# A change to a kernel

A Trainium2 kernel in raw Bass. Each change is traced through the code before it is run; then its result is given, and at the end why.

## The inputs

From the reference program:

~~~python
D_MODEL = 1024
BATCH = 1
SEQ = 1024
DEPTH = 1
DEC_BATCH = 8
DEC_SEQ = 8
PAST_LEN = 8192
PAGE_SIZE = 128
EPS = 1e-6
CONV_W = 4
LRU_WIDTH = D_MODEL
LRU_BLOCKS = 16
LRU_BLOCK = LRU_WIDTH // LRU_BLOCKS
LRU_C = 8.0
GLA_HEADS = 4
GLA_DK = D_MODEL // (2 * GLA_HEADS)
GLA_DV = D_MODEL // GLA_HEADS
GLA_RANK = 16
GLA_TAU = 16.0
GLA_CHUNK = 64
SSD_HEADS = 16
SSD_HEADDIM = D_MODEL // SSD_HEADS
SSD_WIDTH = SSD_HEADS * SSD_HEADDIM
SSD_GROUPS = 2
SSD_STATE = 64
SSD_CHUNK = 64
SSD_CONV_CH = SSD_WIDTH + 2 * SSD_GROUPS * SSD_STATE
MEM_TOKENS = 256
XA_HEADS = 4
XA_HD = D_MODEL // XA_HEADS
D_FF = 256 * (-(-(8 * D_MODEL) // (3 * 256)))
N_BRANCH = 3
IN_SIZES = (LRU_WIDTH, LRU_WIDTH,
            GLA_HEADS * GLA_DK, GLA_HEADS * GLA_DK, GLA_HEADS * GLA_DV, GLA_HEADS * GLA_DV, GLA_RANK,
            SSD_WIDTH, SSD_CONV_CH, SSD_HEADS,
            N_BRANCH * D_MODEL)
N_IN = sum(IN_SIZES)
kernel_name = 'hybrid_lru_gla_ssd_decoder_step'
~~~

The reference program's inputs, by name, type and shape:

~~~text
x_prompt: float32 [1, 1024, 1024]
x_sample: float32 [8, 8, 1024]
mem_prompt: float32 [1, 256, 1024]
state_lru_h: float32 [1, 8, 1024]
state_lru_conv: float32 [1, 8, 3, 1024]
state_gla_S: float32 [1, 8, 4, 128, 256]
state_ssd_h: float32 [1, 8, 16, 64, 64]
state_ssd_conv: float32 [1, 8, 3, 1280]
cache_mem_k: float32 [1, 8, 256, 4, 256]
cache_mem_v: float32 [1, 8, 256, 4, 256]
norm_mix: float32 [1, 1024]
w_in: float32 [1, 1024, 10528]
lru_conv_w: float32 [1, 4, 1024]
lru_conv_b: float32 [1, 1024]
lru_wa: float32 [1, 16, 64, 64]
lru_ba: float32 [1, 1024]
lru_wx: float32 [1, 16, 64, 64]
lru_bx: float32 [1, 1024]
lru_lambda: float32 [1, 1024]
w_lru_out: float32 [1, 1024, 1024]
gla_w_alpha: float32 [1, 16, 512]
gla_b_alpha: float32 [1, 512]
gla_norm: float32 [1, 256]
w_gla_out: float32 [1, 1024, 1024]
ssd_conv_w: float32 [1, 4, 1280]
ssd_conv_b: float32 [1, 1280]
ssd_dt_bias: float32 [1, 16]
ssd_a_log: float32 [1, 16]
ssd_d: float32 [1, 16]
ssd_norm: float32 [1, 1024]
w_ssd_out: float32 [1, 1024, 1024]
w_mix_out: float32 [1, 1024, 1024]
norm_xattn: float32 [1, 1024]
norm_mem: float32 [1, 1024]
w_xq: float32 [1, 1024, 1024]
w_xk: float32 [1, 1024, 1024]
w_xv: float32 [1, 1024, 1024]
w_xo: float32 [1, 1024, 1024]
norm_ffn: float32 [1, 1024]
w_ffn_gate: float32 [1, 1024, 2816]
w_ffn_up: float32 [1, 1024, 2816]
w_ffn_down: float32 [1, 2816, 1024]
norm_final: float32 [1024]
~~~

## The kernel

This version passes the check below. Parts that the changes do not touch are left out, as marked.

~~~python
from contextlib import ExitStack
import concourse.bass as bass
from concourse import mybir
F32 = mybir.dt.float32
F32R = mybir.dt.float32r
ALU = mybir.AluOpType
ACT = mybir.ActivationFunctionType
AX_X = mybir.AxisListType.X
P = 128
D = 1024
DT = D // P
LP = 1024
# ... lines 13 to 15 left out
T = LP + TS
TT = LP // P
GROUPS = [(0, 384), (384, 384), (768, 320)]
# ... lines 19 to 22 left out
SH, HD, NS = 16, 64, 64
# ... lines 24 to 74 left out
for _q in range(2 * TT):
    OWN_BANK |= {f"sy{_q}:{_i}": _i for _i in range(3)} | {f"ss{_q}:{_i}": 3 + _i for _i in range(2)}
# ... lines 77 to 83 left out
OWN_BANK |= {"po": 4, f"ss{2 * TT}:0": 3, f"ss{2 * TT + 1}:0": 4, f"sy{2 * TT}:0": 0, f"sy{2 * TT + 1}:0": 1}
# ... lines 85 to 91 left out
def plan():
# ... lines 93 to 103 left out
    def banks(name, n=len(GROUPS)):
        jobs.extend(f"{name}:{g}" for g in range(n))
    def use(tiles, *names, n=len(GROUPS)):
        for name in names:
            banks(name, n)
# ... lines 109 to 111 left out
    for c in range(TT + 1):
        if c == 2:
            jobs.extend(["pk0", "pk1"])
        banks(f"xt{c}", 2)
    def out_jobs(b, name):
        for t in range(DT):
# ... lines 118 to 120 left out
            if b == 2:
                if t == 0:
                    banks("mt0", 2)
                    banks("mt1", 2)
# ... lines 125 to 128 left out
    for t in range(DT):
# ... lines 130 to 133 left out
        banks(f"lr{t}")
        banks(f"li{t}")
# ... lines 136 to 138 left out
    banks("lt", 2)
    out_jobs(0, "lru_out")
    for h in range(GH):
        banks(f"ga{h}")
# ... lines 143 to 147 left out
        banks(f"gt{h}")
# ... lines 149 to 162 left out
    for t in range(CT):
        use([("in", C_XBC + t * P)], f"sx{t}")
        if t:
            banks(f"st{t - 1}")
    for t in range(DT):
        use([("in", C_Z + t * P)], f"sz{t}")
        banks(f"zt{t - 1}" if t else "qt")
    banks(f"zt{DT - 1}")
# ... lines 171 to 177 stand in the diff
        gap(("q", q, 1))
    jobs.extend(["po", "si0"])
    for b in range(NB):
        jobs.extend([f"ub{b}"] + ([f"si{b + 1}"] if b + 1 < NB else []) + [f"uc{b}"])
        gap(("s", b))
    q = 2 * TT
    banks(f"ss{q}", 1)
    banks(f"ss{q + 1}", 1)
    banks(f"sy{q}", 1)
    banks(f"sy{q + 1}", 1)
# ... lines 188 to 190 left out
    for t in range(DT):
        use([("mix", t * P)], f"mx{t}")
        if t == DT - 1:
            banks("vt0", 2)
        memory(f"mx{t}")
        if t in (1, 3):
            banks(f"kt{t // 2}", 2)
    for t in range(DT):
        use([("xq", t * P)], f"xq{t}")
        memory(f"xq{t}")
        if t == 4:
            banks("vt1", 2)
    banks("xs0", 2)
    for c in range(TT):
        banks(f"xp{c}", 2)
        if c < PAIRS:
            banks(f"sk{2 * c}", 4)
        if c + 1 < TT:
            banks(f"xs{c + 1}", 2)
        if 1 <= c <= PAIRS:
            banks(f"sp{c - 1}", 1)
        if c < PAIRS:
            banks(f"sk{2 * c + 1}", 4)
        if 1 <= c <= PAIRS:
            banks(f"so{c - 1}", 1)
        banks(f"xv{c}", 2)
        if 1 <= c <= PAIRS:
            banks(f"sw{c - 1}", 1)
# ... lines 219 to 227 left out
    for g in range(len(GROUPS)):
        for t in range(DT):
            jobs.append(f"fd{FC - 1}_{t}:{g}")
            if (g, t) in LAST:
                banks(f"yt{LAST[g, t]}", 2)
    for c in range(GROUPS[-1][0] // P, TT + 1):
        banks(f"yt{c}", 2)
# ... lines 235 to 244 left out
STEP = {name: n + 1 for n, name in enumerate(("eps", "sc", "nb", "dt_raw", "dt_done", "h_zero", "dab", "cz"))}
STEP |= {name: n + 1 for n, name in enumerate(("lam_exp", "dt_exp", "yi", "mem_std"))}
# ... lines 247 to 250 left out
def build(nc, ins, outs):
    I, O = ins, outs
    ctx = ExitStack()
    with ctx:
        def sb(name, shape, dt=F32):
            return ctx.enter_context(nc.sbuf_tensor(name, shape, dt))
        def sem(name):
            return ctx.enter_context(nc.semaphore(name))
# ... lines 259 to 292 left out
        WK = sb("WK", [P, 8 * WT])
# ... lines 294 to 314 left out
        ST = sb("ST", [P, 48])
# ... lines 316 to 318 left out
        PM = ctx.enter_context(nc.psum_tensor("PM", [P, 2, 512], F32))
        DTK = wk(7, 288).rearrange("p (s c h) -> p s c h", s=2, c=TT + 1)
        H_ssd = wk(7, 512, 288)
        CBM = wk(7, 256, 800)
        DBC = wk(7, SH, 1056)
        DTB, ALOG = wk(7, SH, 1072), wk(7, SH, 1088)
        DAB = wk(6, 128, D)
        CZ = wk(6, 512).rearrange("p (b t) -> p b t", b=NB)
# ... lines 327 to 332 stand in the diff
            return wk(4, 32, D + 48 * (c % 2))
        def WJ(c):
            return wk(4, 16, D + 48 * (c % 2) + 32)
        def EL(c):
            return wk(4, 16, D + 96 + 16 * (c % 2)) if c < TT else wk(3, 128, D)
        def YZ(q):
            return wk(4, 512, q % 2 * 512)[0:P if q < 2 * TT else TS]
# ... lines 340 to 347 left out
        def XDT(q):
            c, g = divmod(q, 2)
            if g == 0 and c < TT:
                return Yhf[:, 0:4, c * P:(c + 1) * P].rearrange("p k (a d) -> p k a d", a=2)
            if g == 0:
                return Yhf[0:TS, :, LP:T].rearrange("p (k a) d -> p k a d", a=2)
            return pairs(wk(5, 512)) if c < TT else pairs(wk(1, 512)[0:TS])
        def XW(q):
            c, g = divmod(q, 2)
            if g == 0:
                return Yhf[:, 4:8, c * P:(c + 1) * P]
            return wk(5, 512, 512).rearrange("p (k w) -> p k w", k=4)
# ... lines 360 to 382 left out
        def first_token(b):
            return LP + LS * min(b, 4)
        def own(b):
            return LP + LS * b - first_token(b)
# ... lines 387 to 461 left out
        def ready(eng, name):
            i, n = JOB[name]
            eng.wait_ge(ps_ready[i], n + 1)
        def read(eng, name):
            i, n = JOB[name]
            eng.wait_ge(ps_free[i], n + 1)
        def free_bank(eng, name):
            i, n = JOB[name]
            if n:
                eng.wait_ge(ps_free[i], n)
# ... lines 472 to 490 left out
        def bank(name):
            return PS[:, JOB[name][0]]
        def done(ins, name):
            ins.then_inc(ps_ready[JOB[name][0]], 1)
        def freed(ins, name):
            ins.then_inc(ps_free[JOB[name][0]], 1)
        n_stores = [0]
        sems = {}
        def S(name):
            if name not in sems:
                sems[name] = sem(name)
            return sems[name]
# ... lines 503 to 518 left out
        def seqs(ap):
            return ap[:, LP:T].rearrange("p (b l) -> p b l", b=NB)
        def bc(ap, n):
            return ap.unsqueeze(2).broadcast_to([ap.shape[0], ap.shape[1], n])
# ... lines 523 to 626 left out
        def _(pool):
# ... lines 628 to 656 left out
            link(pool.memset(rmask[:, 0:LP].rearrange("p (a c) -> p a c", c=GCH)[:, :, 0:1], 0.0))
# ... lines 658 to 674 left out
            def weight_x(q, part=None):
# ... lines 676 to 679 left out
                def per_head(ap):
                    ap = ap[0:n, 8 * g:8 * g + 8].rearrange("p (k a) -> p k a", a=2)
                    return ap.unsqueeze(3).broadcast_to([n, 4, 2, HD])
# ... lines 683 to 685 left out
                if part != "skip" and c < TT:
                    if q >= 2:
                        ready(pool, f"sy{q - 2}:0")
                    pool.tensor_tensor(XW(q).rearrange("p k (a d) -> p k a d", a=2), x, per_head(WJ(c)), ALU.mult)
# ... lines 690 to 699 left out
            for q in range(2, 2 * TT):
                weight_x(q)
                if q % 3 == 2 and q > 2:
                    split_to(w0 + (q - 5) // 3 + SLOTS + 1)
            q = 2 * TT
            ready(pool, f"sy{q - 1}:0")
            weight_x(q, "state")
# ... lines 707 to 712 stand in the diff
            weight_x(q + 1, "skip")
            split_to(W_UNITS)
            pool.wait_ge(S("nrm_sq"), NSQ + 1)
            for m in range(NP * UNITS):
                u, i = divmod(m, NP)
                first, second = raw(u, 0), raw(u, 1)
# ... lines 719 to 740 left out
        def _(pe):
            def project_group(name, w, g, Rh, Rl, last=True):
                t0, n = GROUPS[g]
                free_bank(pe, f"{name}:{g}")
# ... lines 745 to 749 left out
                if last:
                    done(mm, f"{name}:{g}")
            def first_group(name, first, end):
                t0, n = GROUPS[0]
                w = ("lx0", "lg0").index(name)
                if first == 0:
                    pe.wait_ge(w_split, w + 1)
                    pe.wait_ge(masks, NMASK)
                    free_bank(pe, f"{name}:0")
# ... lines 759 to 765 left out
                if end == 3 * DT:
                    done(mm, f"{name}:0")
            def fill(gap):
                for name, t, g, first, end in GAPS[gap]:
                    w = FIRST_W["in", C_GATE + int(name[2]) * D + t * P]
                    t0, n = GROUPS[g]
                    if first == 0:
                        pe.wait_ge(w_split, w + 1)
                        free_bank(pe, f"{name}:{g}")
# ... lines 775 to 778 left out
                    if end == 3 * DT:
                        done(mm, f"{name}:{g}")
# ... lines 781 to 784 left out
            def project_by_tile(names, w, by_tile, between={}):
                pe.wait_ge(w_split, w + 2)
                for name in names:
                    for g in range(len(GROUPS)):
                        free_bank(pe, f"{name}:{g}")
                for k in range(DT):
# ... lines 791 to 793 left out
                    for j, name in enumerate(names):
                        for i, (L, R) in enumerate(((Wh, Hh), (Wh, Hl), (Wl, Hh))):
                            for g, (t0, n) in enumerate(GROUPS):
# ... lines 797 to 799 left out
                                if k == DT - 1 and i == 2:
                                    done(mm, f"{name}:{g}")
            def project_memory(behind, Rh, Rl):
# ... lines 803 to 809 left out
                free_bank(pe, name)
# ... lines 811 to 814 left out
                done(mm, name)
            def project_tokens(name, w, Ah=Hh, Al=Hl):
                pe.wait_ge(w_split, w + 2)
                slots = slice(w % SLOTS, w % SLOTS + 2) if w % SLOTS < SLOTS - 1 else slice(0, SLOTS, SLOTS - 1)
                for c in range(TT + 1):
                    n = P if c < TT else TS
                    if c % 2 == 0:
                        free_bank(pe, f"{name}:{c // 2}")
# ... lines 823 to 828 left out
                    if c % 2 or c == TT:
                        done(mm, f"{name}:{c // 2}")
            def turn(out, in_, n):
                return pe.transpose(out, in_, ident[0:n, 0:n])
            def turn_tile(name, src):
                for c in range(TT + 1):
                    n = P if c < TT else TS
                    if c % 4 == 0:
                        free_bank(pe, f"{name}:{c // 4}")
                    mm = turn(bank(f"{name}:{c // 4}")[0:n, (c % 4) * P:(c % 4 + 1) * P], src[:, c * P:c * P + n], P)
                    if c % 4 == 3 or c == TT:
                        done(mm, f"{name}:{c // 4}")
            def fp32_all(name, lhsT, rhs):
                for g, (t0, n) in enumerate(GROUPS):
                    free_bank(pe, f"{name}:{g}")
                    done(pe.matmul(bank(f"{name}:{g}")[:, 0:n], lhsT, rhs[:, t0:t0 + n], start=True, stop=True),
# ... lines 845 to 857 left out
            def turn_memory(i):
                name = f"mt{i}"
                pe.wait_ge(S("mem_scaled"), 2)
                for k in range(DT):
                    if k % 4 == 0:
                        free_bank(pe, f"{name}:{k // 4}")
                    mm = turn(bank(f"{name}:{k // 4}")[:, k % 4 * P:(k % 4 + 1) * P], MR[:, i, k * P:(k + 1) * P], P)
                    if k % 4 == 3:
                        done(mm, f"{name}:{k // 4}")
            def turn_vectors():
# ... lines 868 to 870 left out
                done(mm, "pk0")
                for k in range(CT):
                    mm = turn(bank("pk1")[:, k * QROW:(k + 1) * QROW], WK[0:QROW, WT + k * P:WT + (k + 1) * P], QROW)
                done(mm, "pk1")
            pe.wait_ge(masks, 2)
            for c in range(TT + 1):
# ... lines 877 to 880 left out
                for k in range(DT):
                    if k % 4 == 0:
                        free_bank(pe, f"xt{c}:{k // 4}")
                    mm = turn(bank(f"xt{c}:{k // 4}")[:, (k % 4) * P:(k % 4) * P + n],
                              wk(5 + c % 2)[0:n, k * P:(k + 1) * P], n)
                    if k % 4 == 3:
                        done(mm, f"xt{c}:{k // 4}")
# ... lines 888 to 910 left out
            for k in range(DT):
                if k % 4 == 0:
                    free_bank(pe, f"lt:{k // 4}")
                mm = turn(bank(f"lt:{k // 4}")[0:36, (k % 4) * P:(k % 4 + 1) * P], CB[:, k, :], P)
                if k % 4 == 3:
                    done(mm, f"lt:{k // 4}")
# ... lines 917 to 924 left out
            def turn_last(h):
# ... lines 926 to 928 left out
                for v in range(2):
                    mm = turn(PM[:, 1, v * P:v * P + TS], YA[0:TS, 2 * h + 1, 256 + v * P:256 + (v + 1) * P], TS)
                mm.then_inc(S("ot"), 1)
            log_gates(0)
            for h in range(GH):
# ... lines 934 to 952 left out
                def turn_o(c):
# ... lines 954 to 958 left out
                    for v in range(2):
                        mm = turn(PM[:, 1, v * P:v * P + n],
# ... lines 961 to 964 left out
                def scores(c):
                    n = P if c < TT else TS
                    cols = slice(c * P, c * P + n)
                    name = f"go{h}_{c}:1"
                    free_bank(pe, name)
                    done(pe.matmul(bank(name)[0:n, 0:n], KT[:, cols], QT[:, cols], start=True, stop=True), name)
                def outer(c):
                    if h or c:
                        pe.wait_ge(S("s_upd"), 16 * h + c)
                    pe.matmul(PM[:, 0, 0:256], KEt[0:64, c, :], V[0:64, c, :], start=True, stop=True).then_inc(S("ds"), 1)
                    name = f"go{h}_{c}:2"
                    free_bank(pe, name)
                    done(pe.matmul(bank(name)[:, 0:256], KEt[64:128, c, :], V[64:128, c, :], start=True, stop=True), name)
                scores(0)
                outer(0)
                for c in range(TT):
# ... lines 981 to 985 left out
                    free_bank(pe, f"{name}:0")
# ... lines 987 to 995 left out
                    done(pe.matmul(out[64:128, 0:DV], QT[:, c * P + 64:c * P + 128], St(2 * c + 1), start=False, stop=True,
# ... lines 997 to 1003 left out
                for p in range(NB // 2):
                    fill((h, TT, p))
                    pe.wait_ge(S("s_upd"), 16 * h + TT + 2 * p)
                    if p == 0:
                        free_bank(pe, f"{name}:2")
                    for b in (2 * p, 2 * p + 1):
                        mm = pe.matmul(PM[:, 0, 0:256] if b % 2 == 0 else bank(f"{name}:2")[:, 0:256], KEm[:, b, :],
# ... lines 1011 to 1013 left out
                        else:
                            done(mm, f"{name}:2")
                    if p == 0:
                        read(pe, f"{name}:1")
                        free_bank(pe, f"{name}:0")
                        pe.matmul(bank(f"{name}:0")[0:n, 0:DV], att(c)[0:n, 0:n], V[0:n, c, :], start=True, stop=False,
                                  skip_group_check=True)
                    for b in (2 * p, 2 * p + 1):
# ... lines 1022 to 1026 left out
                        else:
                            done(mm, f"{name}:0")
# ... lines 1029 to 1035 left out
            bT, cT = wk(0), wk(1)
            b_tok = wk(2).rearrange("p (c n) -> p c n", c=TT + 1)
            pe.wait_ge(S("dt_in"), 80)
            free_bank(pe, "dtt")
# ... lines 1040 to 1042 left out
            done(mm, "dtt")
            for t in range(CT):
                project(f"sx{t}", FIRST_W["in", C_XBC + t * P], Hh, Hl)
                if t:
                    pe.wait_ge(S("s_act"), t)
                    turn_tile(f"st{t - 1}", wk(4) if t - 1 < DT else bT)
            for t in range(DT + 1):
# ... lines 1050 to 1054 left out
                else:
                    pe.wait_ge(S("sconv"), CT)
                    for k in range(CT):
                        if k % 4 == 0:
                            free_bank(pe, f"qt:{k // 4}")
                        mm = turn(bank(f"qt:{k // 4}")[0:27, (k % 4) * P:(k % 4 + 1) * P], CQ[:, k, :], P)
                        if k % 4 == 3 or k == CT - 1:
                            done(mm, f"qt:{k // 4}")
            def sums(c):
                n = P if c < TT else TS
                cols = slice(c * P, c * P + n)
                le, gt = (m_le, m_gt) if c < TT else (s_le, s_gt)
                da = DTK[0:n, 1, c, :]
                if c == 0:
                    pe.wait_ge(S("s_act"), CT)
                    pe.wait_ge(S("dve_step"), STEP["dt_done"])
                    read(pe, f"st{CT - 2}:2")
                else:
                    pe.wait_ge(S("sc_exp"), c)
                    pe.wait_ge(S("cbm"), c)
                def c_dot_b(g):
                    return pe.matmul(PM[0:n, 0, 160 + g * P:160 + g * P + n], bT[64 * g:64 * g + 64, cols],
                                     cT[64 * g:64 * g + 64, cols], start=True, stop=True)
                c_dot_b(0)
                pe.matmul(PM[0:n, 0, 0:16], le[:], da, start=True, stop=True)
                pe.matmul(PM[0:n, 0, 16:32], gt[:], da, start=True, stop=True)
                if c < TT:
                    pe.matmul(PM[:, 0, 32:48], ones[:], da, start=True, stop=True).then_inc(S("cb0"), 1)
                else:
                    pe.wait_ge(S("dve_step"), STEP["dab"])
                    pe.matmul(PM[:, 0, 32:160], ones[0:n], DAB[0:n], start=True, stop=True)\
# ... lines 1086 to 1088 left out
            def decays(q):
# ... lines 1090 to 1094 left out
                for i in range(8 // m):
                    free_bank(pe, f"{name}:{i}")
                    done(pe.matmul(bank(f"{name}:{i}")[0:n].rearrange("p (h i) -> p h i", i=n), gt[:],
                                   RM(q)[:, i * m:(i + 1) * m], start=True, stop=True), f"{name}:{i}")
            def products(q):
                c, g = divmod(q, 2)
                n = P if c < TT else TS
                cols = slice(c * P, c * P + n)
                name = f"sy{q}"
# ... lines 1104 to 1119 stand in the diff
                                   start=True, stop=True)
                done(mm, f"{name}:0")
            def turn_y(q):
                n = P if q < 2 * TT else TS
                pe.wait_ge(S("y_norm"), q + 1)
                if q:
                    pe.wait_ge(S("sy_lo"), q)
                for k in range(4):
                    mm = turn(PM[:, 1, k * P:k * P + n], YZ(q)[:, k * P:(k + 1) * P], n)
# ... lines 1129 to 1143 left out
            read(pe, f"sy{2 * TT - 1}:2")
            free_bank(pe, "po")
            for k in range(4):
                mm = turn(bank("po")[:, k * P:(k + 1) * P], H_ssd[:, k * P:(k + 1) * P], P)
            done(mm, "po")
            pe.wait_ge(S("dve_step"), STEP["cz"])
            pe.wait_ge(S("sc_exp"), TT + 1)
# ... lines 1151 to 1153 left out
            def turn_state(b):
                name = f"si{b}"
                pe.wait_ge(S(f"h_in{b % 2}"), 16 * 2 * (b // 2 + 1))
                free_bank(pe, name)
                for k in range(4):
                    mm = turn(bank(name)[:, k * P:(k + 1) * P], wk(0, P, b % 2 * 512 + k * P), P)
                done(mm, name)
            turn_state(0)
            for b in range(NB):
                name = f"ub{b}"
                pe.wait_ge(S("bm"), b + 1)
                free_bank(pe, name)
# ... lines 1166 to 1168 left out
                done(mm, name)
# ... lines 1170 to 1172 left out
                for g in range(2):
                    mm = pe.matmul(PM[0:TS, g, :], CZ[64 * g:64 * g + 64, b, :],
# ... lines 1175 to 1178 left out
                free_bank(pe, name)
                for k in range(4):
                    mm = turn(bank(name)[:, k * P:(k + 1) * P], wk(2, P, b % 2 * 512 + k * P), P)
                done(mm, name)
                fill(("s", b))
            q = 2 * TT
            pe.wait_ge(S("act_step"), STEP["yi"])
# ... lines 1186 to 1194 left out
            def turn_kv(name, src, last):
                read(pe, f"{last}:0")
                for m in range(2):
                    free_bank(pe, f"{name}:{m}")
                    for t in range(4):
                        mm = turn(bank(f"{name}:{m}")[:, t * P:(t + 1) * P], src[:, t, m * P:(m + 1) * P], P)
                    done(mm, f"{name}:{m}")
            for t in range(DT):
                name, w = f"mx{t}", FIRST_W["mix", t * P]
                pe.wait_ge(w_split, w + 1)
                if t == 0:
                    for g in range(3):
                        free_bank(pe, f"mx0:{g}")
# ... lines 1208 to 1213 left out
                for g in range(3):
# ... lines 1215 to 1222 left out
                    done(mm, f"{name}:{g}")
# ... lines 1224 to 1228 left out
            def sum_norm(i, parts):
                for part in parts:
# ... lines 1231 to 1234 left out
                    pe.matmul(PM[:, part % 2, 0:n], ones[:], SQ[i][:, t0:t0 + n], start=True, stop=True)\
# ... lines 1236 to 1244 left out
            def scores(c):
# ... lines 1246 to 1248 left out
                for h in range(XH):
                    if h % 2 == 0:
                        free_bank(pe, f"{name}:{h // 2}")
# ... lines 1252 to 1255 left out
                    if h % 2:
                        done(mm, f"{name}:{h // 2}")
            def turn_probs(c):
# ... lines 1259 to 1261 left out
                for k in range(DT):
                    if k % 4 == 0:
                        free_bank(pe, f"{name}:{k // 4}")
                    mm = turn(bank(f"{name}:{k // 4}")[:, k % 4 * P:k % 4 * P + n], Pr(c)[0:n, k * P:(k + 1) * P], n)
                    if k % 4 == 3:
                        done(mm, f"{name}:{k // 4}")
            def attend(c):
                name = f"xv{c}"
                for k in range(DT):
                    if k % 4 == 0:
                        read(pe, f"xp{c}:{k // 4}")
                        free_bank(pe, f"{name}:{k // 4}")
# ... lines 1274 to 1277 left out
                    if k % 4 == 3:
                        done(mm, f"{name}:{k // 4}")
            def turn_keys(b):
                i, n = KV_AT["k", b]
                pe.wait_ge(S(f"kv_in{i}"), n)
                for h in range(XH):
                    name = f"sk{b}:{h}"
                    free_bank(pe, name)
# ... lines 1286 to 1289 left out
                    done(mm, name)
            def sample_scores(b):
# ... lines 1292 to 1296 left out
                for k in range(2):
                    for h in range(XH):
                        mm = pe.matmul(PM[32 * h:32 * h + 32, b // 2 % 2, b % 2 * M:(b % 2 + 1) * M],
# ... lines 1300 to 1302 left out
            def turn_sample_probs(j):
                name = f"sp{j}:0"
                pe.wait_ge(S("sp_p"), j + 1)
                free_bank(pe, name)
                for i in range(4):
                    mm = turn(bank(name)[:, i * P:(i + 1) * P], Ps[:, i * P:(i + 1) * P], P)
                done(mm, name)
            def sample_attend(j):
                name = f"so{j}:0"
                read(pe, f"sp{j}:0")
                free_bank(pe, name)
# ... lines 1314 to 1321 left out
                done(mm, name)
# ... lines 1323 to 1417 left out
        def _(act):
# ... lines 1419 to 1543 left out
            def roots_x(c):
# ... lines 1545 to 1547 left out
                if c == 0:
                    act.wait_ge(S("dve_step"), STEP["eps"])
# ... lines 1550 to 1560 left out
            act.activation(LAM[:, 0], LAM[:, 0], ACT.Exp, scale=-1.0).then_inc(S("act_step"), 1)
# ... lines 1562 to 1581 left out
            for t in range(DT):
# ... lines 1583 to 1587 left out
                if t == 0:
                    act.wait_ge(S("dve_step"), STEP["sc"])
# ... lines 1590 to 1638 left out
            for h in range(GH):
# ... lines 1640 to 1645 left out
                act.wait_ge(S("dve_step"), STEP["nb"])
# ... lines 1647 to 1654 left out
                link(act.activation(A[0], A[0], ACT.Exp, scale=-1.0))
# ... lines 1656 to 1660 left out
                act.activation(A[2], A[1], ACT.Exp, scale=-1.0 / 16)
                act.activation(A[3], A[1], ACT.Exp, scale=1.0 / 16).then_inc(S("gl_exp"), 1)
                act.wait_ge(S("gl_d"), h + 1)
                act.activation(A[0], A[0], ACT.Exp, scale=-1.0 / 16).then_inc(S("gl_ed"), 1)
# ... lines 1665 to 1692 left out
                for c in range(TT + 1):
# ... lines 1694 to 1714 left out
                    st = ST[0:n, 24 + q % 2:25 + q % 2]
                    link(act.activation(on(c)[0:n], bank(f"{name}:0")[0:n, 0:DV], ACT.Square, accum_out=st))
                    act.activation(st, st, ACT.Sqrt, bias=EPSC[0:n], scale=1.0 / DV).then_inc(S("g_std"), 1)
# ... lines 1718 to 1731 left out
            act.wait_ge(S("dve_step"), STEP["dt_raw"])
            act.activation(DT1, DTK[:, 0].rearrange("p c h -> p (c h)"), ACT.Relu)
            act.activation(ALOG, ALOG, ACT.Exp)
            link(act.activation(DT0, DTK[:, 0].rearrange("p c h -> p (c h)"), ACT.Abs))
            act.activation(DT0, DT0, ACT.Exp, scale=-1.0).then_inc(S("act_step"), 1)
# ... lines 1737 to 1740 left out
            xin_p = xin[:, 0:HIST + LP]
            xin_s = xin[:, HIST + LP:HIST + LP + NB * (HIST + LS)].rearrange("p (b c) -> p b c", b=NB)
            b_tok = wk(2).rearrange("p (c n) -> p c n", c=TT + 1)
# ... lines 1744 to 1753 left out
            def put_turned(name, dst, scratch, t, signal):
                for a in range(3):
                    read(act, f"{name}:{a}")
                act.dma_start(scratch[0:LP, t * P:(t + 1) * P].rearrange("(c p) n -> p c n", p=P),
                              dst[:, 0:8]).then_inc(S(signal), 16)
                act.dma_start(scratch[LP:T, t * P:(t + 1) * P], dst[0:TS, 8]).then_inc(S(signal), 16)
            def put_x(t):
                if t < DT:
# ... lines 1762 to 1764 left out
                    copy_turned(f"st{t}", dst, 0.5)
                    put_turned(f"st{t}", dst, x_scr, t, "x_put")
                else:
                    copy_turned(f"st{t}", b_tok)
            for t in range(CT):
# ... lines 1770 to 1772 left out
                for g, (t0, n) in enumerate(GROUPS):
                    np_ = min(n, LP - t0)
# ... lines 1775 to 1778 left out
                freed(act.activation(xin_s[:, :, HIST:], bank(f"{name}:2")[:, LP - 768:T - 768]
# ... lines 1780 to 1792 left out
            for t in range(DT):
# ... lines 1794 to 1813 left out
                for tail, cols in zip(tails, (slice(0, 768), slice(768, SCC))):
                    store(O["p_ssd_conv"][0, 0, :, cols], tail[0:3])
                    store(O["s_ssd_conv"][0].rearrange("b k f -> (b k) f")[:, cols], tail[3:27])
# ... lines 1817 to 1836 left out
            def state_out(dst, src, signal):
                d = dst.rearrange("(g k h) p n -> g (h p) k n", g=2, k=4)
                s = src.rearrange("p (k g n) -> p k g n", k=4, g=2)
                for g in range(2):
                    act.dma_start(d[g], s[:, :, g]).then_inc(signal, 16)
            def exp_sums(c):
                n = P if c < TT else TS
# ... lines 1844 to 1850 stand in the diff
                m = 512 // n
                for i in range(8 // m):
                    ready(act, f"{name}:{i}")
                    freed(act.activation(RM(q)[:, i * m:(i + 1) * m],
                                         bank(f"{name}:{i}")[0:n].rearrange("p (h i) -> p h i", i=n), ACT.Exp),
                          f"{name}:{i}")
            def roots_y(q):
                n = P if q < 2 * TT else TS
                act.wait_ge(S("y_gated"), q + 1)
                st = ST[0:n, 28 + q % 2:29 + q % 2]
                link(act.activation(YT[0:n, 0:512], YZ(q), ACT.Square, scale=0.5, accum_out=st))
                act.activation(st, st, ACT.Sqrt, bias=EPSC[0:n], scale=1.0 / 512).then_inc(S("y_std"), 1)
            def hi_y(q):
# ... lines 1864 to 1866 left out
                for k in range(4):
                    ins = act.activation(Yh[:, 4 * g + k, c * P:c * P + n], PM[:, 1, k * P:k * P + n], ACT.Copy,
# ... lines 1869 to 1877 left out
            for q in range(2 * TT):
# ... lines 1879 to 1885 left out
                act.wait_ge(S("x_used"), q + 1)
# ... lines 1887 to 1908 left out
            act.wait_ge(S("dve_step"), STEP["cz"])
# ... lines 1910 to 1922 left out
            act.activation(YI[0][0:TS], PM[0:TS, 0, :], ACT.Copy)
            act.activation(YI[1][0:TS], PM[0:TS, 1, :], ACT.Copy).then_inc(S("act_step"), 1)
# ... lines 1925 to 1937 left out
            def load_xt(t):
                cols = slice(t * P, (t + 1) * P)
                act.dma_start(XT[:, t % 2, 0:TT], I["x_prompt"][0, :, cols].rearrange("(c p) f -> p c f", p=P))\
                    .then_inc(S(f"xt_in{t % 2}"), 16)
                act.dma_start(XT[0:TS, t % 2, TT], I["x_sample"].rearrange("b l f -> (b l) f")[:, cols])\
# ... lines 1943 to 1953 left out
            def roots(i):
                for part, (t0, n) in enumerate(SUM_GROUPS):
                    act.wait_ge(S("nrm_mm"), 3 * i + part + 1)
                    act.activation(SQ[i][:, t0:t0 + n], PM[:, part % 2, 0:n], ACT.Sqrt, bias=EPSC[:], scale=1.0 / D)\
# ... lines 1958 to 1995 left out
            def probs(c):
# ... lines 1997 to 2001 left out
                for h in range(XH):
                    ins = act.activation(Pr(c)[0:n, h * M:(h + 1) * M],
                                         bank(f"{name}:{h // 2}")[0:n, h % 2 * M:(h % 2 + 1) * M], ACT.Exp, bias=ST[0:n, 32 + 4 * (c % 2) + h:33 + 4 * (c % 2) + h],
# ... lines 2005 to 2034 left out
            def sample_probs(j):
# ... lines 2036 to 2038 left out
                for i in range(2):
                    col = 4 * (j % 2) + i
                    ins = act.activation(Ps[:, i * M:(i + 1) * M], PM[:, j % 2, i * M:(i + 1) * M], ACT.Exp,
# ... lines 2042 to 2050 left out
            def sample_outputs(j):
                name = f"sw{j}:0"
                ready(act, name)
                for i in range(2):
                    b = 2 * j + i
                    ins = act.activation(Hh[:, :, LP + LS * b:LP + LS * b + LS].rearrange("p (h k) t -> p h k t", h=XH),
# ... lines 2057 to 2162 left out
            for c in range(TT + 1):
# ... lines 2164 to 2166 left out
                st = ST[0:n, c:c + 1]
                link(act.activation(wk(4 + c % 2)[0:n, 0:D].rearrange("p (a f) -> p a f", a=2), turned(c), ACT.Square,
                                    accum_out=st))
                act.activation(st, st, ACT.Sqrt, bias=EPSC[0:n], scale=1.0 / D).then_inc(S("nrm_std"), 1)
            act.wait_ge(stored, 16 * n_stores[0])
        @block.vector
        def _(dve):
# ... lines 2174 to 2184 left out
            def scale_memory():
                dve.wait_ge(S("act_step"), STEP["mem_std"])
# ... lines 2187 to 2242 left out
            dve.memset(EPSC[:], EPS).then_inc(S("dve_step"), 1)
# ... lines 2244 to 2285 left out
            dve.wait_ge(S("act_step"), STEP["lam_exp"])
# ... lines 2287 to 2290 left out
            dve.tensor_scalar(SC[:, :, 1:3], PV[:, :, R_BA:R_BX + 1], 0.5, None, MUL).then_inc(S("dve_step"), 1)
# ... lines 2292 to 2338 left out
            dve.tensor_scalar(LAM[:, 3, 0:GH], PV[:, 0:GH, R_GLA], -1.0, None, MUL).then_inc(S("dve_step"), 1)
            def chunks(ap, size):
                return ap.rearrange("p (a c) -> p a c", c=size)
            for h in range(GH):
# ... lines 2343 to 2354 left out
                for src, dst, size in ((A[1][:, 0:LP], A[0][:, 0:LP], GCH), (A[1][:, LP:T], A[0][:, LP:T], LS)):
# ... lines 2356 to 2360 left out
                dve.tensor_copy(ST[:, 0:16], chunks(A[2][:, 0:LP], GCH)[:, :, GCH - 1])
# ... lines 2362 to 2378 left out
                dve.tensor_tensor(QZ, mid(QT[:, LP:T], NB), seqm[:], MUL).then_inc(S("s_zero"), 1)
# ... lines 2380 to 2388 left out
                dve.tensor_tensor(KEm, mid(KEt[0:TS, 8], NB), bc(seqcol[:], DK), MUL).then_inc(S("kem"), 1)
                def gate_o(c):
# ... lines 2391 to 2394 left out
                    dve.tensor_tensor(r, PM[:, 1, 0:256].rearrange("p (v t) -> p v t", v=2)[:, :, 0:n],
# ... lines 2396 to 2402 left out
                def scale_o(c):
# ... lines 2404 to 2407 left out
                    st = ST[0:n, 24 + q % 2:25 + q % 2]
                    if c < TT:
                        link(dve.reciprocal(st, st))
                    else:
                        freed(dve.reciprocal(st, st), f"{name}:2")
                        read(dve, f"{name}:2")
                    freed(dve.tensor_scalar(on(c)[0:n], bank(f"{name}:0")[0:n, 0:DV], st, None, MUL), f"{name}:0")
                def updates(c):
                    name = f"go{h}_{c}:2"
                    dve.wait_ge(S("ds"), h * 15 + c + 1)
                    stt(St(2 * c + 1), St(2 * c), ST[:, 2 * c:2 * c + 1], PM[:, 0, 0:256], MUL, ADD)\
# ... lines 2419 to 2438 left out
                for b in range(NB):
# ... lines 2440 to 2446 left out
                    stt(So(b), Sb(b), ST[:, 16 + b:17 + b], PM[:, 0, 0:256] if b % 2 == 0 else bank(f"{name}:2")[:, 0:256],
# ... lines 2448 to 2465 left out
            dve.memset(DTK[:, 1], 0.0).then_inc(S("dve_step"), 1)
            dve.wait_ge(S("dve_step"), STEP["dt_raw"])
            dve.wait_ge(S("act_step"), STEP["dt_exp"])
# ... lines 2469 to 2473 left out
            dve.tensor_tensor(DTK[:, 1], tl[2].rearrange("p (c h) -> p c h", c=TT + 1), mid(ALOG, TT + 1), MUL)\
                .then_inc(S("dve_step"), 1)
            dve.wait_ge(S("dve_step"), STEP["dt_done"])
            xin = wk(3)
            xin_p = xin[:, 0:HIST + LP]
            xin_s = xin[:, HIST + LP:HIST + LP + NB * (HIST + LS)].rearrange("p (b c) -> p b c", b=NB)
            b_tok = wk(2).rearrange("p (c n) -> p c n", c=TT + 1)
            b_tok = wk(2).rearrange("p (c n) -> p c n", c=TT + 1)
            link(dve.memset(xin_p[:, 0:HIST], 0.0))
            for t in range(CT):
                for g in range(3):
                    read(dve, f"sx{t}:{g}")
                if 1 <= t <= DT:
                    ready(dve, f"st{t - 1}:2")
# ... lines 2488 to 2504 left out
            dve.memset(H_ssd, 0.0).then_inc(S("dve_step"), 1)
            dve.wait_ge(S("dve_step"), STEP["h_zero"])
            def heads(ap):
                return ap.rearrange("p (h d) -> p h d", d=HD)
            def tile_sums(c):
                n = P if c < TT else TS
                le = m_le if c < TT else s_le
                dve.wait_ge(S("sc_exp"), c + 1)
                dve.tensor_tensor(WJ(c)[0:n], EC(c)[0:n, 16:32], DTK[0:n, 0, c, :], MUL).then_inc(S("wj"), 1)
                for g in range(2):
                    ins = dve.tensor_tensor(CBM[0:n, g * P:g * P + n], PM[0:n, 0, 160 + g * P:160 + g * P + n], le[:], MUL)
                ins.then_inc(S("cbm"), 1)
            def decay_steps(q):
# ... lines 2518 to 2520 left out
                dve.tensor_tensor(RM(q), bc(DTK[0:n, 1, c, 8 * g:8 * g + 8], n), mid(le[:], 8), MUL)\
# ... lines 2522 to 2529 left out
            def mark(ins):
                chain[0] += 1
                ins.then_inc(dve_chain, 1)
                return chain[0]
            def outputs(q):
                c, g = divmod(q, 2)
                n = P if c < TT else TS
# ... lines 2537 to 2558 stand in the diff
                ins.then_inc(S("x_used"), 1)
                dve.wait_ge(S("x_used"), q + 1)
                dve.wait_ge(S(f"z_in{q % 2}"), 16 * (q // 2 + 1))
                dve.tensor_tensor(YZ(q), y, YZ(q), MUL).then_inc(S("y_gated"), 1)
            def scale_y(q):
                n = P if q < 2 * TT else TS
# ... lines 2565 to 2568 left out
            def split_y(q):
# ... lines 2570 to 2572 left out
                cols = slice(c * P, c * P + n)
                for k in range(4 * g, 4 * g + 4):
                    ins = stt(Yl[:, k, cols], PM[:, 1, k % 4 * P:k % 4 * P + n], PV[:, k, R_NSSD:R_NSSD + 1],
                              Yh[:, k, cols].bitcast(F32), MUL, SUB)
                ins.then_inc(S("sy_lo"), 1)
            for b in range(NB):
                ins = dve.tensor_scalar(DAB[0:TS, b * SH:(b + 1) * SH], DTK[0:TS, 1, TT, :], seqcol[:, b:b + 1],
                                        None, MUL)
            ins.then_inc(S("dve_step"), 1)
            decay_steps(0)
            tile_sums(0)
            decay_steps(1)
# ... lines 2585 to 2591 stand in the diff
                    dve.wait_ge(S("y_std"), q)
                outputs(q)
                if q % 2 == 0:
                    tile_sums(q // 2 + 1)
                if q + 2 < 2 * TT:
                    matrices(q + 2)
                if q:
# ... lines 2599 to 2601 left out
            dve.tensor_tensor(CZ, mid(wk(1)[:, LP:T], NB), seqm[:], MUL).then_inc(S("dve_step"), 1)
            decay_steps(2 * TT)
            for b in range(NB):
# ... lines 2605 to 2607 left out
                dve.tensor_scalar(wk(5 + b % 2, P, D)[0:TS], b_tok[0:TS, TT, :], seqcol[:, b:b + 1], None, MUL)\
                    .then_inc(S("bm"), 1)
                read(dve, f"si{b}")
                new = wk(2, 512, b % 2 * 512)
                for g in range(2):
                    r = slice(64 * g, 64 * g + 64)
                    kept = mark(dve.tensor_tensor(heads(new[r]), heads(wk(1, 512, b % 2 * 512)[r]),
                                                  bc(EL(TT)[r, b * SH + 8 * g:b * SH + 8 * g + 8], HD), MUL))
                dve.wait_ge(dve_chain, kept)
                ready(dve, f"ub{b}")
                freed(dve.tensor_tensor(new, new, bank(f"ub{b}"), ADD), f"ub{b}")
# ... lines 2619 to 2623 left out
            dve.wait_ge(S("act_step"), STEP["yi"])
# ... lines 2625 to 2679 left out
            def probs(c):
# ... lines 2681 to 2686 left out
                dve.tensor_tensor(p, p, bc(sums, M), MUL).then_inc(S("x_p"), 1)
            def outputs(c):
                n = P if c < TT else TS
                name = f"xv{c}"
                for a in range(2):
                    cols = slice(c * P, c * P + n)
                    dve.wait_ge(S("xo_hi"), 2 * c + a + 1)
                    freed(dve.tensor_tensor(Hl[:, 4 * a:4 * a + 4, cols],
                                            bank(f"{name}:{a}").rearrange("p (k t) -> p k t", k=4)[:, :, 0:n],
                                            Hh[:, 4 * a:4 * a + 4, cols].bitcast(F32), SUB), f"{name}:{a}")
# ... lines 2697 to 2703 left out
            def sample_maxima(j):
                dve.wait_ge(S("kb_s"), 2 * j + 2)
                mx = ST[:, 4 * (j % 2):4 * (j % 2) + 2]
                link(dve.tensor_reduce(mx, PM[:, j % 2].rearrange("p (b m) -> p b m", b=2), AX_X, ALU.max))
                dve.tensor_scalar(mx, mx, -(XD ** -0.5), None, MUL).then_inc(S("sp_max"), 1)
            def sample_probs(j):
# ... lines 2710 to 2713 left out
                dve.tensor_tensor(p, p, bc(sums, M), MUL).then_inc(S("sp_p"), 1)
# ... lines 2715 to 2720 left out
            def sample_outputs(j):
                name = f"sw{j}:0"
                dve.wait_ge(S("so_hi"), j + 1)
                for i in range(2):
                    b = 2 * j + i
                    hi, lo = (A[:, :, LP + LS * b:LP + LS * b + LS].rearrange("p (h k) t -> p h k t", h=XH)
# ... lines 2727 to 2917 left out
            def scale_result(c):
                n = P if c < TT else TS
                dve.wait_ge(S("nrm_std"), 6 + c + 1)
                st = ST[0:n, c:c + 1]
# ... lines 2922 to 2960 left out
    ins = {name: nc.dram_tensor(f"in_{name}", arrays[f"in_{name}"].shape, F32, kind="ExternalInput").ap()
           for name in _INS}
# ... lines 2963 to 2966 left out
~~~

## The check

Each version is built for the chip and then run in the instruction-level simulator with its race detector on. The run must end, and the outputs must be finite and agree with the reference within bounds. A version can fail by a data race, a semaphore race, a deadlock, NaN or inf, wrong values, a read of memory that it has not written, or a refusal by the build. The simulator fills memory that was never written with NaN and refuses most reads of bytes that still belong to an earlier tile.

## Change 1, to the kernel above

~~~diff
--- before.py
+++ after.py
@@ -171,7 +171,7 @@
     banks("ss0", 2)
     banks("ss1", 2)
     for q in range(2 * TT):
-        banks(f"sy{q}")
+        banks(f"sy{q}", 2 + q % 2)
         gap(("q", q, 0))
         if q + 2 < 2 * TT:
             banks(f"ss{q + 2}", 2)
@@ -327,6 +327,8 @@
         YI = [wk(7, 512, 288), wk(0, 512)]
         Yhf = at("Yhf", [P, DT, T], F32, 2 * HALF)
         Ylf = at("Ylf", [P, DT, T], F32, 3 * HALF)
+        def H_at(c):
+            return H_ssd.rearrange("p (h d) -> p h d", d=HD) if c % 2 == 0 else Yhf[:, :, LP:T]
         def XS(c):
             return wk(2 + c % 3, D, P if c % 3 == 0 else 0)
         def EC(c):
@@ -707,6 +709,7 @@
             weight_x(q + 1, "state")
             split_to(w0 + DT)
             pool.wait_ge(S("wx2"), 2)
+            pool.wait_ge(S("x_used"), 2 * TT - 1)
             weight_x(q, "skip")
             pool.wait_ge(S("si_mm"), NB)
             read(pool, f"ub{NB - 1}")
@@ -1104,16 +1107,21 @@
                 pe.wait_ge(S("m"), q + 1)
                 pe.wait_ge(S("xdt"), q + 1)
                 if c < TT:
-                    if q >= 2:
-                        read(pe, f"sy{q - 2}:2")
+                    if g == 0:
+                        if c:
+                            read(pe, f"sy{q - 1}:2")
+                        else:
+                            pe.wait_ge(S("dve_step"), STEP["h_zero"])
                     else:
-                        pe.wait_ge(S("dve_step"), STEP["h_zero"])
+                        free_bank(pe, f"{name}:2")
+                        for a in range(2):
+                            mm = pe.matmul(bank(f"{name}:2")[64 * a:64 * a + 64].rearrange("p (k w) -> p k w", k=4),
+                                           b_tok[0:n, c, 64 * a:64 * a + 64], XW(2 * c + a), start=True, stop=True)
+                        done(mm, f"{name}:2")
                     free_bank(pe, f"{name}:1")
-                    done(pe.matmul(bank(f"{name}:1")[0:n], cT[64 * g:64 * g + 64, cols], H_ssd[64 * g:64 * g + 64],
+                    done(pe.matmul(bank(f"{name}:1")[0:n].rearrange("p (h d) -> p h d", d=HD),
+                                   cT[64 * g:64 * g + 64, cols], H_at(c)[64 * g:64 * g + 64],
                                    start=True, stop=True), f"{name}:1")
-                    free_bank(pe, f"{name}:2")
-                    done(pe.matmul(bank(f"{name}:2")[64 * g:64 * g + 64].rearrange("p (k w) -> p k w", k=4),
-                                   b_tok[0:n, c, 64 * g:64 * g + 64], XW(q), start=True, stop=True), f"{name}:2")
                 free_bank(pe, f"{name}:0")
                 for h in range(8):
                     mm = pe.matmul(bank(f"{name}:0")[0:n, h * HD:(h + 1) * HD], RM(q)[:, h], XDT(q)[:, h // 2, h % 2],
@@ -1844,7 +1852,13 @@
                 m = 16 if c < TT else 128
                 act.wait_ge(S("sums"), c + 1)
                 act.activation(EC(c)[0:n], PM[0:n, 0, 0:32], ACT.Exp)
-                act.activation(EL(c), PM[:, 0, 32:32 + m], ACT.Exp).then_inc(S("sc_exp"), 1)
+                if c < TT:
+                    for g in range(2):
+                        ins = act.activation(EL(c)[64 * g:64 * g + 64, 0:8], PM[64 * g:64 * g + 64, 0, 32 + 8 * g:40 + 8 * g],
+                                             ACT.Exp)
+                else:
+                    ins = act.activation(EL(c), PM[:, 0, 32:32 + m], ACT.Exp)
+                ins.then_inc(S("sc_exp"), 1)
             def exp_decays(q):
                 n = P if q < 2 * TT else TS
                 name = f"ss{q}"
@@ -2537,22 +2551,23 @@
                 hs = slice(8 * g, 8 * g + 8)
                 name = f"sy{q}"
                 y = YT[0:n, 0:512]
-                st = H_ssd[64 * g:64 * g + 64]
+                if c < TT and g == 1:
+                    ready(dve, f"{name}:2")
+                    freed(dve.tensor_tensor(H_at(c + 1), H_at(c + 1), heads(bank(f"{name}:2")), ADD), f"{name}:2")
                 ready(dve, f"{name}:0")
                 if c < TT:
                     ready(dve, f"{name}:1")
                     freed(dve.tensor_tensor(heads(y), heads(bank(f"{name}:1")[0:n]), bc(EC(c)[0:n, hs], HD), MUL),
                           f"{name}:1")
-                    kept = mark(dve.tensor_tensor(heads(st), heads(st), bc(EL(c)[64 * g:64 * g + 64, hs], HD), MUL))
+                    if g == 0:
+                        kept = mark(dve.tensor_tensor(H_at(c + 1), H_at(c), bc(EL(c)[:, 0:8], HD), MUL))
                     read(dve, f"{name}:1")
                 else:
                     y_state = mark(dve.tensor_tensor(heads(y), heads(YI[g][0:n]), bc(EC(c)[0:n, hs], HD), MUL))
                     dve.wait_ge(dve_chain, y_state)
                 freed(dve.tensor_tensor(y, y, bank(f"{name}:0")[0:n], ADD), f"{name}:0")
-                if c < TT:
+                if c < TT and g == 0:
                     dve.wait_ge(dve_chain, kept)
-                    ready(dve, f"{name}:2")
-                    freed(dve.tensor_tensor(st, st, bank(f"{name}:2")[64 * g:64 * g + 64], ADD), f"{name}:2")
                 dve.wait_ge(S("xd"), q + 1)
                 read(dve, f"{name}:0")
                 ins = dve.tensor_tensor(y, y, wk(3)[0:n, g * 512:(g + 1) * 512], ADD)
@@ -2585,7 +2600,7 @@
             matrices(0)
             matrices(1)
             for q in range(2 * TT):
-                ready(dve, f"sy{q}:0")
+                ready(dve, f"sy{q}:2" if q % 2 else f"sy{q}:0")
                 if q + 2 < 2 * TT:
                     decay_steps(q + 2)
                 if q:
~~~

### Trace

1. The hunks in order.
 - Plan: `banks(f"sy{q}", 2 + q % 2)`. Even q gets jobs :0 and :1; odd q gets :0, :1, :2.
 - `H_at(c)`: even c is H_ssd (wk(7), 512 columns at 288) viewed [128, 8, 64]; odd c is `Yhf[:, :, LP:T]`, [128, DT=8, T-LP=TS].
 - Pool: an added wait `x_used >= 2*TT-1 = 15` before `weight_x(q, "skip")`, q=16.
 - PE `products`: the state update moves to odd q, two matmuls into one bank; the state read uses H_at(c).
 - ACT `exp_sums`: EL(c) becomes per-half, columns 0:8.
 - DVE `outputs`: decay into H_at(c+1) at g=0, add at g=1.
 - DVE main loop: `ready` on sy{q}:2 for odd q.

2. Shapes. `own` uses `LP + LS*b`, and DEC_BATCH*DEC_SEQ = 64, so TS = 64 and T = 1088 (groups end 768+320 = 1088). Yhf is [128, 8, 1088]; its tail slice is [128, 8, 64], stride 1088. H_ssd's view is [128, 8, 64]. These match, head by head: k is the head, d the 64 values.

3. Do old names for the removed jobs survive? Other readers of `sy{q}:2`: `read(pe, f"sy{2 * TT - 1}:2")` is q=15, odd, exists. `products` reads `sy{q-1}:2` for g=0, c≥1: q-1 odd, exists. Pool uses `sy{q-2}:0`, exists. The tail uses sy16:0 and sy17:0. OWN_BANK still lists sy{even}:2, bank 2; whether an unused key is checked lies in left-out lines, though OWN_BANK assigns by name.

4. Bank order of jobs. For q < 2*TT, sy{q}:i sits in bank i. Within bank 2 the jobs are now sy1:2, sy3:2, ..., sy15:2, plus whatever `gap` places there. `gap(("q", q, 0))` follows the banks call; its body and GAPS are left out. PE order inside `products` is :2, :1, :0 in different banks, so the order within each bank keeps the plan order.

5. PE state update at q=1: `free_bank(sy1:2)`, then for a=0 and 1, output partitions 64a..64a+63, lhsT `b_tok[0:n, 0, 64a:64a+64]`, rhs `XW(0 + a)`. XW(0) is Yhf[:, 4:8, 0:128], XW(1) is wk(5,512,512). The two start=True groups write different quadrants (0-1 and 2-3) of one bank, and the Trainium skill's PSUM page limits a start clear to the written quadrants. Neither accumulates further. Legal.
 Is XW(2c) still live at q=2c+1? XW for g=0 is column block c, unique per c. Its contents are later overwritten by Yh writes: `Yh[:, 4*g+k, c*P:...]` in `hi_y`. hi_y(2c) writes k=0..3, which is the XDT(2c) region; hi_y(2c+1) writes 4..7, the XW(2c) region. Are these the same bytes? `Yhf` is at 2*HALF and Yh presumably the same place as F32R. hi_y(2c+1) needs y_norm of 2c+1, after y_gated(2c+1), after DVE `ready sy{2c+1}:0`, which PE signals after the :2 matmuls. Ordered.

6. XW(odd) = wk(5,512,512), single buffer shared by odd q. Pool at q=3 waits `ready(pool, "sy1:0")`; the :2 matmuls of q=1 precede :0 in PE order, and matmuls complete in order. Pool writing XW(2) at q=2 waits sy0:0 and hits its own columns, so nothing conflicts. The `xdt >= q+1` wait covers XW(q) and XW(q-1) alike.

7. Pool's own-head weights: `weight_x` uses WJ(c), wk(4) two slots by c%2. Unchanged. The overwrites of EC/EL slots c%2: `exp_sums(c+2)` waits `sums`. EL(c) is now read only at outputs(2c), g=0, earlier than before. That helps.

8. EL contents. Before, all 128 partitions held 16 heads. Now partition half g, columns 0:8 hold exp of PM[64g.., 32+8g..40+8g], heads 8g..8g+7. `bc(EL(c)[:, 0:8], HD)` gives partitions of group g their own heads. For c=TT: EL(8) = wk(3,128,D), all 128 as before. Are columns 8:16 of EL(c<TT) read elsewhere? The only printed use is EL(TT). `ins.then_inc` sits on the second activation; ScalarE is a strict FIFO, and both the EC and first-half writes precede it, as the EC write already preceded the signal. The first half's PM read is similarly covered.

9. H parity chain. c=0, q=0: PE reads H_at(0)=H_ssd[0:64] after h_zero. DVE outputs(0): kept = H_at(1) = H_ssd * EL(0). PE q=1 (g=1) reads H_at(0)[64:128], which is not overwritten since H_at(1) is another buffer. DVE outputs(1): ready sy1:2, then H_at(1) += bank. q=2: PE reads `sy1:2` freed, reads H_at(1). q=3 reads H_at(1)[64:128] with no wait of its own, but PE already waited at q=2. outputs(2) writes H_at(2)=H_ssd from H_at(1).
 Does that write race with PE's q=1 read of H_ssd[64:128]? DVE outputs(1) waited `ready sy1:1` before; and outputs(2) follows. Ordered. outputs(4) writes H_at(3)... at c=2, H_at(3) is the tail; PE's q=3 read of it was covered by ready sy3:1. Final: c=7, H_at(8) = H_ssd, used by `po` after `read(pe, "sy15:2")`. Good.

10. Same-engine DVE ordering. outputs(1)'s add reads H_at(1) written by kept in outputs(0), after `dve.wait_ge(dve_chain, kept)` under `g == 0`. Kept: ordered. outputs(2) kept reads H_at(1) written by the add of outputs(1): is there a wait? The add is `freed` on ps_free for sy1:2. Before outputs(2), DVE needs a wait on it; previously the same state add fed the next same-g step two iterations later. The printed outputs(1) lines after the add include ready sy1:0, sy1:1, `read(dve, "sy1:1")`, and `read(dve, "sy1:0")`, `x_used >= 2`. These are waits for DVE's own later increments. DVE is strict FIFO, completion in order, and a wait on a later own instruction's completion (sy1:1 freed after the add) implies the add finished. In outputs(1) `read(dve, "sy1:1")` closes it. The same argument covered EC and YT uses before.

11. Tail slice ownership. Yhf[:, :, LP:T] is also XDT(16), `Yhf[0:TS, :, LP:T]`, written by Pool `weight_x(16, "skip")`. The last DVE and PE read of H_at(7): PE q=15 reads [64:128] and q=14 reads [0:64]; DVE kept in outputs(14) reads all. `x_used` is incremented once per outputs, so ≥15 means outputs(0..14) done, including kept (`dve_chain` waited). PE q=14's read is covered by ready sy14:1. PE q=15 reads partitions 64:128, whereas XDT(16) writes partitions 0:TS = 0:64. Disjoint. Further, the Pool waits `ready(pool, "sy15:0")` earlier, which follows the :1 matmul. Closed twice.
 Is the state call `weight_x(q,"state")` touching the tail? With c=8 its target is in left-out lines.

12. Who else uses that tail before q=0? Yhf/Yh at 2*HALF shares bytes with whatever preceded, and Pool wrote XDT(0) in the same buffer with its own waits. The first DVE write is outputs(0), after ready sy0:0, which follows `xdt >= 1`, thus the Pool's write of the Yhf region and its clearing waits. Those waits may cover only some bytes, but matmuls of the earlier projections are in PE order before sy0. Hidden stores or DMAs from the region cannot be seen. The hi_y writes for c<8 reach only columns below LP. Yl is a separate buffer.

13. fp32 against fp32r. The state matmul at `cT` and `H_at(c)` is F32 in both: Yhf is declared F32. A rhs of [64, 8, 64] with stride 1088 and output rearranged likewise is legal, 512 columns, one bank. Does the simulator or build object to writing F32 into bytes read as F32R? XDT already uses these bytes so.

14. DVE add operands: H_at(c+1) twice (same start partition) and one PSUM input. Fine.

15. Deadlock check. DVE main loop, q=1: `ready sy1:2` comes before `decay_steps(3)`. PE's :2 for q=1 needs m≥2, xdt≥2, free_bank(sy1:2). m≥2 is from matrices(1), before the loop. q=3: m≥4 is from matrices(3) in iteration q=1; before that `decay_steps(3)`. But does decay_steps(q+2) overwrite RM(q), still read by PE's :0 matmuls of q?

16. Old code: `ready(dve, f"sy{q}:0")` guaranteed products(q) finished before `decay_steps(q+2)` writes RM(q+2). If RM alternates by q%2, RM(3) is RM(1), and PE reads `RM(q)[:, h]` in the eight :0 matmuls after :2. With the new wait, sy1:2 is signalled first, before :1 and :0. DVE then runs `decay_steps(3)`, writing `RM(3)`. Is another wait inside? Lines 2518 to 2520 are left out, and RM's definition (340-347) too. Three RM buffers are possible: `decay_steps(0)`, `decay_steps(1)` run ahead, and step q+2 waits for products(q), which fits two. Against this, bank 0: is the ready of :0 implied by PE order? No; PE issues :2, then waits possibly on free_bank :1 and :0. The old wait at the loop top seems to exist exactly for RM reuse. For even q it stays :0.

17. Could the wait be meant so the add starts early? The add is inside outputs(q), which has its own `ready ... :2` and `ready ... :0`. So the loop-top change is needed for nothing else; it opens a window of nine matmuls in which DVE overwrites RM(1) while PE reads it. ps_ready of bank 0 is not waited elsewhere before decay_steps(3) in printed lines; iteration 1 begins straight after iteration 0's tail for q≥1.

18. Weighing. State ping-pong, EL halves, bank quadrants and the tail reuse close. The exposed place is RM: `ready(dve, "sy1:2")` no longer covers the :0 matmuls that read RM(1), while `decay_steps(3)` writes RM(3). If RM has two slots and the left-out head of decay_steps holds no wait, a data race is met at q=1. The forecast is a data race.

Verdict before the run: it fails with a data race (chance of passing: 22 in 100).

### Result

The version failed with a data race.

~~~text
RaceCondition: Single-core race (core 0)
WRITE(WK) without proper synchronization with prior op READ(WK) which is PE instruction #7595, but this WRITE is only synchronized with PE instructions through #7593.
Prior Instruction I-10989 :  PE Matmult wait:S[ps_free0]>=87 out=[dt.float32@PS_set:[[3072, 128], [1, 64]]] in=[dt.float32@WK_set+5760:[[9216, 128], [1, 64]], dt.float32@WK_set+6912:[[9216, 128], [1, 128]]] start_tensor_calc=True stop_tensor_calc=True tile_size=(128, 128) tile_position=(0, 0) 
Current Instruction I-27533 : DVE TensorTensor wait:S[ps_ready2]>=105 out=[dt.float32@WK_set+6912:[[9216, 128], [1, 1024]]] in=[dt.float32@WK_set+8232:[[9216, 128], [1, 8], [0, 128]], dt.float32@m_le_set:[[128, 128], [0, 8], [1, 128]]] op=AluOpType.mult  update:S[r]++1
~~~

## Trying a fix

Step 16 found it. PE #7595, waiting on `ps_free0`>=87, is the first `sy1:0` matmul reading WK+6912; #7593 closes `sy1:2`. DVE's `decay_steps(3)` write waits only on `ps_ready2`>=105. The loop top must wait for `sy{q}:0`, last in `products`; `outputs` already waits for :2.

~~~diff
--- before.py
+++ after.py
@@ -2601,5 +2601,5 @@
             matrices(1)
             for q in range(2 * TT):
-                ready(dve, f"sy{q}:2" if q % 2 else f"sy{q}:0")
+                ready(dve, f"sy{q}:0")
                 if q + 2 < 2 * TT:
                     decay_steps(q + 2)
~~~

The signal of `sy{q}:0` comes from the last matmul that reads `RM(q)`, so `decay_steps(q + 2)` can no longer overtake any of the eight. No new circle of waits arises, since these matmuls need nothing from `outputs(q)`. The `H_at` handover, the halves of `EL` and the bank counts stay. What remains is a hidden fault after q = 1, such as the reuse of the tail of `Yhf`; the printed waits appear to cover it. Chance of passing: 88 in 100.

The patched version passed the check.

The run confirms that the race was at the moved wait; the patched version was not run on a chip. The patch cures the fault. It gives up an overlap: the state add can no longer start while the :0 matmuls run. Issuing the :2 matmuls of `products` behind the :0 ones would let the :2 signal cover the `RM(q)` reads, but Pool's `ready(pool, f"sy{q - 2}:0")` would then no longer cover the :2 reads of the shared odd `XW` slot. No run tested the other hunks, such as the added Pool wait, alone.

## Why change 1 failed

A semaphore raised by one PE matmul or transpose covers that instruction and the matmuls and transposes issued before it, never those issued after it. Before the change the loop top waited for the last instruction of `products`, so the one wait protected every read of the reused slot.

A chip can be harmed too (not run): the Trainium skill's architecture page calls unsynchronised access to the same memory a real hazard.

The trace in hindsight. The forecast was right. Steps 15 to 17 decided it, and on the race they hold: they set the moved wait against PE's issue order and named the exact pair of the message. Step 17 is wrong that the moved wait is needed for nothing else: with the old wait at the loop top, the state add cannot start before the :0 matmuls end. Step 10 counts `ready` of sy1:0 and sy1:1 among the waits for DVE's own increments; PE raises those two, and it is `read(dve, "sy1:1")` that closes the case, as the step itself ends. Step 16 rested on left-out lines, the definition of `RM` and the head of `decay_steps`; the message settles both doubts, since the write lands where the matmul reads and nothing there orders it. Steps 3, 11 and 12 left unseen lines open (the `OWN_BANK` entries, the "state" target, earlier users of the tail); the pass of the patched version is consistent with them on the simulator.

To carry over. When a change swaps a consumer's wait from one bank's signal to an earlier one, list every buffer that the old wait also protected, here the reused `RM` slot read by the later :0 matmuls, and check for each that the new signal, or some other wait, still covers it.
